# A change to a kernel

A Trainium2 kernel in Tile for eight cores. Each change is traced through the code before it is run; then its result is given, and at the end why.

## The inputs

From the reference program:

~~~python
D_MODEL = 1024
BATCH = 1
SEQ = 256
DEPTH = 1
CHUNK = 64
D_CONV = 3 * D_MODEL // 4
CONV_WIDTH = 31
D_SSM = D_MODEL // 4
SSM_GROUP = 16
N_SSM_GROUPS = D_SSM // SSM_GROUP
SSM_STATE = 64
D_IN = 2 * D_CONV + D_SSM + 2 * D_MODEL
N_EXPERTS = 32
TOP_K = 4
D_FF_EXPERT = D_MODEL
SWIGLU_LIMIT = 7.0
SWIGLU_ALPHA = 1.702
MOE_BLOCK = 256
NORM_EPS = 1e-6
kernel_name = "hybrid_conformer_s5_moe_block"
_drawn_inputs = setup_float32
def setup_float32(seed: int = 0) -> dict:
    key = jax.random.key(0)
    ks = jax.random.split(key, 32)
    f32 = jnp.float32
    L, D, G, P, H = DEPTH, D_MODEL, N_SSM_GROUPS, SSM_STATE, SSM_GROUP
    E, F = N_EXPERTS, D_FF_EXPERT
    def nrm(k, shape, scale):
        return jax.random.normal(k, shape, f32) * scale
    log_step = jax.random.uniform(ks[9], (L, G), f32, math.log(1e-3), math.log(1e-1))
    a_re = -0.5 + nrm(ks[7], (L, G, P), 0.01)
    a_im = math.pi * jnp.arange(P, dtype=f32)[None, None, :] + nrm(ks[8], (L, G, P), 0.01)
    return {
        "x": nrm(ks[0], (BATCH, SEQ, D), 1.0),
        "norm_mix_g": 1.0 + nrm(ks[1], (L, D), 0.05),
        "w_in": nrm(ks[2], (L, D, D_IN), D ** -0.5),
        "conv_w": nrm(ks[3], (L, CONV_WIDTH, D_CONV), CONV_WIDTH ** -0.5),
        "conv_b": nrm(ks[4], (L, D_CONV), 0.02),
        "conv_ln_g": 1.0 + nrm(ks[5], (L, D_CONV), 0.05),
        "conv_ln_b": nrm(ks[6], (L, D_CONV), 0.02),
        "w_conv_out": nrm(ks[10], (L, D_CONV, D), D_CONV ** -0.5),
        "ssm_a_re": a_re,
        "ssm_a_im": a_im,
        "ssm_log_step": log_step,
        "ssm_b_re": nrm(ks[11], (L, G, P, H), (2 * H) ** -0.5),
        "ssm_b_im": nrm(ks[12], (L, G, P, H), (2 * H) ** -0.5),
        "ssm_c_re": nrm(ks[13], (L, G, H, P), (2 * P) ** -0.5),
        "ssm_c_im": nrm(ks[14], (L, G, H, P), (2 * P) ** -0.5),
        "ssm_d": nrm(ks[15], (L, D_SSM), 1.0),
        "w_ssm_glu": nrm(ks[16], (L, D_SSM, D_SSM), D_SSM ** -0.5),
        "b_ssm_glu": nrm(ks[17], (L, D_SSM), 0.02),
        "w_ssm_out": nrm(ks[18], (L, D_SSM, D), D_SSM ** -0.5),
        "w_out": nrm(ks[19], (L, D, D), D ** -0.5),
        "norm_ffn_g": 1.0 + nrm(ks[20], (L, D), 0.05),
        "w_router": nrm(ks[21], (L, D, E), D ** -0.5),
        "b_router": nrm(ks[22], (L, E), 0.01),
        "w_gate_up": nrm(ks[23], (L, E, D, 2 * F), D ** -0.5),
        "b_gate_up": nrm(ks[24], (L, E, 2 * F), 0.02),
        "w_down": nrm(ks[25], (L, E, F, D), F ** -0.5),
        "b_down": nrm(ks[26], (L, E, D), 0.02),
        "norm_final_g": 1.0 + nrm(ks[27], (D,), 0.05),
    }
def setup_float32(seed=0):
    import zlib
    import numpy as np
    out = dict(_drawn_inputs(seed))
    spreads = {}
    factors = {'conv_ln_b': 2.916,
     'ssm_a_re': 64.0,
     'b_ssm_glu': 7.726,
     'b_gate_up': 5.38,
     'b_down': 6.171,
     'ssm_a_im': 2.75,
     'ssm_b_re': 4.07,
     'ssm_b_im': 5.884,
     'ssm_c_re': 3.614,
     'ssm_c_im': 3.244}
    for name, (base, spread) in spreads.items():
        noise = np.random.default_rng([zlib.crc32(name.encode()), seed]).standard_normal(out[name].shape)
        drawn = base * np.exp(spread * noise) if base else spread * noise
        out[name] = __import__('jax').numpy.asarray(drawn.astype(out[name].dtype))
    for name, factor in factors.items():
        out[name] = (out[name] * factor).astype(out[name].dtype)
    return out
def setup_inputs():
    return {k: jnp.asarray(v).astype(jnp.bfloat16) for k, v in setup_float32(0).items()}
~~~

## The kernel

This version passes the check below. Parts that the changes do not touch are left out, as marked.

~~~python
import math
import concourse.bass as bass
from concourse import mybir
BF = mybir.dt.bfloat16
F32 = mybir.dt.float32
I32 = mybir.dt.int32
ALU = mybir.AluOpType
AF = mybir.ActivationFunctionType
SYNC = mybir.DependencyInfo(mybir.DependencyClass.Sync, mybir.DependencyReason.DATA)
C = 64
CAP = 64
PASSES = -(-256 // CAP)
EPS = 1e-6
LIM = 7.0
ALPHA = 1.702
C7 = (LIM * ALPHA) / (1.0 + math.exp(-LIM * ALPHA))
GRP = [list(range(8))]
WBUFS = 62
EARLY = 62
def input_shard_spec():
    A = ("core_a", "core_b", "hbm")
    return {
        "conv_w": (None, None, A),
        "conv_b": (None, A),
        "conv_ln_g": (None, A),
        "conv_ln_b": (None, A),
        "w_conv_out": (None, None, A),
        "ssm_a_re": (None, A, None),
        "ssm_a_im": (None, A, None),
        "ssm_log_step": (None, A),
        "ssm_b_re": (None, A, None, None),
        "ssm_b_im": (None, A, None, None),
        "ssm_c_re": (None, A, None, None),
        "ssm_c_im": (None, A, None, None),
        "ssm_d": (None, A),
        "w_ssm_glu": (None, None, A),
        "b_ssm_glu": (None, A),
        "w_ssm_out": (None, None, A),
        "w_out": (None, A, None),
        "w_gate_up": (None, A, None, None),
        "b_gate_up": (None, A, None),
        "w_down": (None, A, None, None),
    }
def kernel(tc, ins, outs):
    nc = tc.nc
    V, S, G, T, SP = nc.vector, nc.scalar, nc.gpsimd, nc.tensor, nc.sync
    out = outs[0]
    def table(name):
        tc.keep_in_program_order(S.preload_act_table_set(name))
    LNEXP, SILU, GELU = "natural_log_exp_and_others", "silu_and_others", "gelu_apprx_tanh_and_others"
    with (
        tc.sbuf_pool(name="wp", bufs=WBUFS) as wp,
        tc.sbuf_pool(name="sb", bufs=1) as sb,
    ):
        p1 = tc.alloc_tile_pool(name="p1", bufs=1)
        pid_sp = nc.sync.partition_id()
        x = sb.tile([128, 2, 1024], BF, name="x", tag="x")
        S.dma_start(out=x[:], in_=ins["x"][0].rearrange("(b p) d -> p b d", b=2))
        pid_v = nc.vector.partition_id()
        identf = sb.tile([128, 128], F32, name="identf")
        G.memset(identf[:], 0.0)
        G.affine_select(out=identf[:], in_=identf[:], compare_op=ALU.not_equal, fill=1.0, base=0, pattern=[[-1, 128]], channel_multiplier=1)
        ident = sb.tile([128, 128], BF, name="ident")
        V.tensor_copy(ident[:], identf[:])
        tio = p1.tile([128, 256], F32, name="tio")
        G.iota(tio[:], pattern=[[1, 256]], base=0, channel_multiplier=0, allow_small_or_imprecise_dtypes=True)
        zb = sb.tile([128, 512], BF, name="zb")
        V.memset(zb[:], 0.0)
        lam = sb.tile([128, 3], BF, name="lam")
        for g in range(2):
            G.dma_start(out=lam[64 * g : 64 * g + 64, 0:1], in_=ins["ssm_log_step"][0, g : g + 1].partition_broadcast(64))
        S.dma_start(out=lam[:, 1:2], in_=ins["ssm_a_re"][0].rearrange("g p -> (g p)").unsqueeze(1))
        S.dma_start(out=lam[:, 2:3], in_=ins["ssm_a_im"][0].rearrange("g p -> (g p)").unsqueeze(1))
        st1 = p1.tile([40, 128], BF, name="st1")
        V.memset(st1[:], 0.0)
        st2 = p1.tile([12, 128], BF, name="st2")
# ... lines 77 to 81 left out
        win = p1.tile([128, 8, 480], BF, name="win", tag="win")
        wv = ins["w_in"][0].rearrange("(k p) f -> p k f", k=8)
        for dst, base, n in ((0, 0, 96), (96, 1536, 32), (128, 768, 96), (224, 1792, 128), (352, 2816, 128)):
            SP.dma_start(out=win[:, :, dst : dst + n], in_=wv[:, :, bass.ds(pid_sp * n + base, n)])
        bre = sb.tile([128, 2, 16], BF, name="bre")
        G.dma_start(out=bre[:, 0, :], in_=ins["ssm_b_re"][0].rearrange("g p h -> (g p) h"))
        G.dma_start(out=bre[:, 1, :], in_=ins["ssm_b_im"][0].rearrange("g p h -> (g p) h"))
        cc = sb.tile([32, 2, 64], BF, name="cc")
        G.dma_start(out=cc[:, 0, :], in_=ins["ssm_c_re"][0].rearrange("g h p -> (g h) p"))
        G.dma_start(out=cc[:, 1, :], in_=ins["ssm_c_im"][0].rearrange("g h p -> (g h) p"))
        wglu = sb.tile([128, 8, 32], BF, name="wglu")
        SP.dma_start(out=wglu[96:128, :, :], in_=ins["w_ssm_glu"][0].rearrange("(r p) f -> p r f", r=8))
        wso = sb.tile([128, 8, 128], BF, name="wso", tag="wso")
        SP.dma_start(out=wso[96:128, :, :], in_=ins["w_ssm_out"][0].rearrange("(r p) f -> p r f", r=8))
        wco = sb.tile([96, 8, 128], BF, name="wco", tag="wco")
        SP.dma_start(out=wco[:], in_=ins["w_conv_out"][0].rearrange("(r p) f -> p r f", r=8))
        wo = sb.tile([128, 1024], BF, name="wo", tag="wo")
        SP.dma_start(out=wo[:], in_=ins["w_out"][0])
        wr = sb.tile([128, 8, 32], BF, name="wr")
        SP.dma_start(out=wr[:], in_=ins["w_router"][0].rearrange("(k p) e -> p k e", k=8))
        stream = []
        def wload(src):
            t = wp.tile([128, 1024], BF, name="wt", tag="wt")
            d = SP.dma_start(out=t[:].rearrange("p (a f) -> p a f", f=src.shape[-1]) if len(src.shape) == 3 else t[:], in_=src)
            n = 4 if len(stream) < EARLY else 7
            if len(stream) >= n:
                tc.add_manual_dep(d.ins, stream[-n].ins.name, SYNC, reason="throttle")
            stream.append(d)
            return t
        def load_up(e):
            gu = ins["w_gate_up"][0, e]
            return [[wload(gu[128 * k : 128 * k + 128, 1024 * hh : 1024 * hh + 1024]) for hh in range(2)] for k in range(8)]
        def load_down(e):
            return [[wload(ins["w_down"][0, e + o, 128 * k : 128 * k + 128, :]) for o in range(2)] for k in range(8)]
        ut = sb.tile([128, 128], BF, name="ut")
        G.memset(ut[:], 0.0)
        G.affine_select(out=ut[:], in_=ut[:], compare_op=ALU.is_ge, fill=1.0, base=0, pattern=[[-1, 128]], channel_multiplier=1)
        ones = sb.tile([128, 128], BF, name="ones")
        G.memset(ones[:], 1.0)
        onef = sb.tile([128, 96], F32, name="onef")
        V.memset(onef[:], 1.0 / 96)
        one8 = sb.tile([8, 96], F32, name="one8")
        V.memset(one8[:], 0.125)
        epst = sb.tile([128, 1], F32, name="epst")
        V.memset(epst[:], EPS)
        iota = sb.tile([128, C], BF, name="iota")
        G.iota(iota[:], pattern=[[1, C]], base=0, channel_multiplier=0, allow_small_or_imprecise_dtypes=True)
        rv = sb.tile([128, 2, 1024], BF, name="rv")
        h2 = sb.tile([128, 4, 2, 256], BF, name="h2")
        gall = sb.tile([128, 2, 32], F32, name="gall")
        with (
            tc.psum_pool(name="mx", bufs=6) as mx,
            tc.psum_pool(name="mh", bufs=1) as mh,
        ):
            def bank(dt=F32, n=512):
                return mx.tile([128, n], dt, name="mxb", tag="mxb")
            pw = mh.tile([128, 512], F32, name="pw")
            def warm(n):
                for _ in range(n):
                    tc.keep_in_program_order(T.matmul(pw[:], zb[:, 0:128], zb[:], start=True, stop=True))
            warm(18)
            sm = sb.tile([128, 16], F32, name="sm")
            dt_, mag, th, den, fr, fi, t0, t1, t2 = (sm[:, i : i + 1] for i in range(9))
            c2, c2r, cs1 = sm[:, 9:11], sm[:, 11:13], sm[:, 13:15]
            lamf = sb.tile([128, 2], F32, name="lamf")
# ... lines 147 to 151 left out
            MAGIC = 12582912.0
# ... lines 153 to 158 left out
            ph = p1.tile([128, 2, 256], F32, name="ph", tag="ph")
            phr = p1.tile([128, 2, 256], F32, name="phr", tag="pz")
# ... lines 161 to 165 left out
            magb = p1.tile([128, 256], F32, name="magb")
            V.tensor_copy(magb[:], mag.to_broadcast([128, 256]))
            junk = p1.tile([128, 1024], BF, name="junk", tag="jx")
            ss = sb.tile([128, 2], F32, name="ss")
            S.activation(junk[:], x[:, 0, :], AF.Square, accum_out=ss[:, 0:1])
            junk2 = p1.tile([128, 1024], BF, name="junk2", tag="j2")
            V.scalar_tensor_tensor(junk2[:], x[:, 1, :], 1.0, x[:, 1, :], ALU.mult, ALU.mult, accum_out=ss[:, 1:2])
            rt = sb.tile([128, 2], F32, name="rt")
# ... lines 174 to 176 left out
            h = p1.tile([128, 2, 1024], BF, name="h", tag="hz")
            for b in range(2):
                V.tensor_scalar(h[:, b, :], x[:, b, :], rt[:, b : b + 1], None, ALU.mult)
            pst = bank(BF, 1024)
            T.transpose(pst[:, 0:40], st1[:, :], ident[0:40, 0:40])
            pc = sb.tile([128, 40], F32, name="pc")
            V.tensor_copy(pc[:], pst[:, 0:40])
            gmix, cw, cb = pc[:, 0:8], pc[0:96, 8:39], pc[0:96, 39:40]
            sc = p1.tile([128, 2, 256], F32, name="sc", tag="sc")
            TAU = 2 * math.pi * (1.0 - 1e-6)
            S.activation(cs1, c2, AF.Sin, scale=TAU)
            sn, cs = sc[:, 0, :], sc[:, 1, :]
            hT = p1.tile([128, 8, 256], BF, name="hT", tag="hT")
            for k in range(8):
                ph_ = bank(BF, 1024)
                for b in range(2):
                    T.transpose(ph_[:, 128 * b : 128 * b + 128], h[:, b, 128 * k : 128 * k + 128], ident[:])
                if k % 2 == 0:
                    V.tensor_scalar(hT[:, k, :], ph_[:, 0:256], gmix[:, k : k + 1], None, ALU.mult)
                else:
                    S.activation(hT[:, k, :], ph_[:, 0:256], AF.Copy, scale=gmix[:, k : k + 1])
            S.activation(sc[:], ph[:], AF.Sin, scale=TAU)
            bd = p1.tile([128, 2, 128], BF, name="bd")
# ... lines 200 to 204 left out
            for i in range(2):
                T.transpose(pbt[:, 128 * i : 128 * i + 128], bd[:, i, :], ident[:])
            bT = p1.tile([128, 256], BF, name="bT")
            V.tensor_copy(bT[96:128, :], pbt[96:128, 0:256])
            m16 = sb.tile([32, 2], F32, name="m16")
            V.reduce_sum(m16[:], identf[0:32, 0:32].rearrange("p (g i) -> p g i", g=2), axis=mybir.AxisListType.X)
            ccd = sb.tile([32, 2, 2, 64], BF, name="ccd")
# ... lines 212 to 229 left out
            for i in range(2):
                T.transpose(pct[:, 32 * i : 32 * i + 32], ccd[:, i, :, :].rearrange("p g s -> p (g s)"), ident[0:32, 0:32])
            cT = sb.tile([128, 3, 32], BF, name="cT")
            ct = sb.tile([128, 4, 32], F32, name="ct")
            V.tensor_scalar(ct[:, 0, :], pct[:, 32:64], fi, None, ALU.mult)
            V.tensor_scalar(ct[:, 1, :], pct[:, 32:64], fr, None, ALU.mult)
            V.scalar_tensor_tensor(ct[:, 2, :], pct[:, 0:32], fr, ct[:, 0, :], ALU.mult, ALU.subtract)
            V.scalar_tensor_tensor(ct[:, 3, :], pct[:, 0:32], fi, ct[:, 1, :], ALU.mult, ALU.add)
            V.tensor_copy(cT[:, 0, :], ct[:, 2, :])
            V.tensor_scalar(cT[:, 1:3, :], ct[:, 2:4, :], -1.0, None, ALU.mult)
            cwf = p1.tile([96, 31], F32, name="cwf")
            V.tensor_scalar(cwf[:], cw, 0.5, None, ALU.mult)
            cwb = p1.tile([96, 31], BF, name="cwb")
            V.tensor_copy(cwb[:], cwf[:])
            dg = p1.tile([96, 31, 96], BF, name="dg")
            for j in range(14):
                V.tensor_scalar(dg[:, j, :], ident[0:96, 0:96], cwf[:, j : j + 1], None, ALU.mult)
            G.tensor_tensor(dg[:, 14:31, :], ident[0:96, 0:96].unsqueeze(1).to_broadcast([96, 17, 96]), cwb[:, 14:31].unsqueeze(2).to_broadcast([96, 17, 96]), ALU.mult)
            G.dma_start(out=st2[9:10, 96:128], in_=ins["ssm_d"][:, :])
            G.dma_start(out=st2[8:9, 96:128], in_=ins["b_ssm_glu"][:, :])
            G.dma_start(out=st2[0:8, :], in_=ins["norm_ffn_g"][0].rearrange("(k p) -> k p", k=8))
            G.dma_start(out=st2[10:11, 0:96], in_=ins["conv_ln_g"][:, :])
            G.dma_start(out=st2[11:12, 0:96], in_=ins["conv_ln_b"][:, :])
            brt = sb.tile([32, 32], BF, name="brt")
            G.dma_start(out=brt[:], in_=ins["b_router"][0].partition_broadcast(32))
            bgr = sb.tile([64, 128], BF, name="bgr")
            G.dma_start(out=bgr[:], in_=ins["b_gate_up"][0].rearrange("e (r p) -> (e r) p", p=128))
            bdn = sb.tile([32, 1024], BF, name="bdn", tag="bdn")
            G.dma_start(out=bdn[:], in_=ins["b_down"][0])
            gf4 = sb.tile([4, 256], BF, name="gf4")
            G.dma_start(out=gf4[:], in_=ins["norm_final_g"].rearrange("(q f) -> q f", q=4))
            def proj(lo, n):
                p = bank()
                for k in range(8):
                    T.matmul(p[0:n, 0:256], win[:, k, lo : lo + n], hT[:, k, :], start=(k == 0), stop=(k == 7))
                return p
            pv = proj(0, 128)
            uT = p1.tile([128, 256], BF, name="uT")
            V.tensor_copy(uT[96:128, :], pv[96:128, 0:256])
            pg = proj(128, 96)
            tg = p1.tile([96, 256], F32, name="tg")
            S.activation(tg[:], pg[0:96, 0:256], AF.Tanh, scale=0.5)
            vp = p1.tile([96, 286], BF, name="vp")
            V.memset(vp[:, 0:30], 0.0)
            V.scalar_tensor_tensor(vp[:, 30:286], tg[:], 1.0, pv[0:96, 0:256], ALU.add, ALU.mult)
            tgc = sb.tile([128, 2, 256], F32, name="tgc")
# ... lines 276 to 279 left out
            for i in range(2):
                T.matmul(pbu[:, 256 * i : 256 * i + 256], bT[96:128, 128 * i : 128 * i + 128], uT[96:128, :], start=(i == 0), stop=True, skip_group_check=True)
            zt = p1.tile([128, 4, 256], F32, name="zt", tag="hz")
            bur, bui = pbu[:, 0:256], pbu[:, 256:512]
# ... lines 284 to 289 left out
            zz = p1.tile([128, 2, 256], F32, name="zz", tag="pz")
# ... lines 291 to 293 left out
            xz = p1.tile([128, 4, 256], BF, name="xz", tag="jx")
# ... lines 295 to 300 left out
            for j in range(31):
                T.matmul(pcv[0:96, 0:256], dg[:, j, :], vp[:, j : j + 256], start=(j == 0), stop=(j == 30))
            cvx = p1.tile([96, 2, 256], F32, name="cvx", tag="ph")
            cv, cx = cvx[:, 0, :], cvx[:, 1, :]
# ... lines 305 to 307 left out
            stt = p1.tile([1, 2, 256], F32, name="stt", tag="j2")
            V.tensor_tensor(cx, cv, pmn[0:96, 0:256], ALU.subtract)
            S.copy(stt[0:1, 0, :], pmn[0:1, 0:256])
            sqv = p1.tile([96, 256], BF, name="sqv")
# ... lines 312 to 315 left out
            pst2 = bank(BF, 1024)
            T.transpose(pst2[:, 0:12], st2[:, :], ident[0:12, 0:12])
            pc2 = sb.tile([128, 12], F32, name="pc2")
            V.tensor_copy(pc2[:], pst2[:, 0:12])
# ... lines 320 to 324 left out
            yt = p1.tile([128, 2, 256], F32, name="yt")
            ya, yf = yt[96:128, 0, :], yt[96:128, 1, :]
            V.scalar_tensor_tensor(ya, uT[96:128, :], dsk, py[96:128, 0:256], ALU.mult, ALU.add)
            yb = sb.tile([128, 256], BF, name="yb")
# ... lines 329 to 332 left out
            evy = p1.tile([128, 8, 256], BF, name="evy", tag="win")
            stg = p1.tile([8, 2, 256], F32, name="stg", tag="sc")
            with tc.collective(replica_groups=GRP, shared_outs=[evy[:], stg[:]], sems=1) as cl:
                (rs,) = cl.sems
                n2 = cl.remote_dma_broadcast_einops(evy[96:128, :, :], yb[96:128, :], remote_sem=rs, repeat="R p f -> S p R f")
# ... lines 338 to 341 left out
            pbg = bank(BF, 1024)
            T.transpose(pbg[:, 0:64], bgr[:], ident[0:64, 0:64])
            bcol = sb.tile([128, 2, 4, 8], F32, name="bcol")
            pbv = pbg[:, 0:64].rearrange("p (e h m) -> p h e m", e=4, h=2)
            V.tensor_scalar(bcol[:, 0, :, :], pbv[:, 0, :, :], ALPHA, None, ALU.mult)
            V.tensor_scalar(bcol[:, 1, :, :], pbv[:, 1, :, :], 1.0, None, ALU.add)
            sel16 = sb.tile([128, 16], F32, name="sel16")
            tc.keep_in_program_order(V.reduce_sum(sel16[:], identf[:].rearrange("p (r j) -> p j r", j=16), axis=mybir.AxisListType.X))
            selt = sb.tile([128, 2, 2, 16], BF, name="selt")
            G.memset(selt[:], 0.0)
            selx = sb.tile([128, 2, 2, 16], BF, name="selx")
            G.memset(selx[:], 0.0)
            for b in range(2):
                V.tensor_copy(selt[:, b, b, :], sel16[:])
                V.tensor_copy(selx[:, b, b, :], ident[:, bass.ds(pid_v * 16, 16)])
            sel32 = sb.tile([128, 32], F32, name="sel32")
            tc.keep_in_program_order(V.reduce_sum(sel32[:], identf[:].rearrange("p (q i) -> p i q", i=32), axis=mybir.AxisListType.X))
            blk = sb.tile([128, 4, 32], F32, name="blk")
            V.tensor_copy(blk[:], sel32[:].unsqueeze(1).to_broadcast([128, 4, 32]))
            q4 = sb.tile([4, 4, 32], BF, name="q4")
            V.tensor_copy(q4[:], ident[0:4, 0:4].unsqueeze(2).to_broadcast([4, 4, 32]))
            V.tensor_scalar(wso[96:128, :, :], wso[96:128, :, :], 0.5, None, ALU.mult)
            hb = sb.tile([128, 1], F32, name="hb")
            V.tensor_scalar(hb[96:128, :], bglu, 0.5, None, ALU.mult)
            wrg = sb.tile([128, 8, 32], F32, name="wrg")
            V.tensor_tensor(wrg[:], wr[:], gffn.unsqueeze(2).to_broadcast([128, 8, 32]), ALU.mult)
            pgf = bank()
            T.matmul(pgf[:, 0:256], q4[:].rearrange("p q i -> p (q i)"), gf4[:], start=True, stop=True)
            gfb = sb.tile([128, 256], F32, name="gfb")
            V.tensor_copy(gfb[:], pgf[:, 0:256])
            px2 = mh.tile([128, 256], F32, name="px2")
            for q in range(4):
                for b in range(2):
                    T.matmul(px2[32 * q : 32 * q + 32, :], selx[:, b, :, :].rearrange("p i b -> p (i b)"), x[:, b, 256 * q : 256 * q + 256], start=(b == 0), stop=False, skip_group_check=True)
            pmu = bank()
            T.matmul(pmu[0:96, 0:256], one8[:], stg[:, 0, :], start=True, stop=True)
            d8 = p1.tile([8, 2, 256], F32, name="d8", tag="jx")
# ... lines 379 to 383 left out
            rl = p1.tile([96, 256], F32, name="rl")
# ... lines 385 to 389 left out
            pay = sb.tile([128, 256], BF, name="pay")
            ev = p1.tile([128, 8, 256], BF, name="ev", tag="hT")
# ... lines 392 to 397 left out
            warm(14)
            with tc.collective(replica_groups=GRP, shared_outs=[ev[:]], sems=1) as cl:
                (rs,) = cl.sems
                n1 = cl.remote_dma_broadcast_einops(ev[:], pay[:], remote_sem=rs, repeat="R p f -> S p R f")
# ... lines 402 to 408 left out
            mm = p1.tile([128, 2, 256], F32, name="mm", tag="pz")
            ob1 = p1.tile([128, 2, 1024], BF, name="ob1", tag="hz")
            V.scalar_tensor_tensor(mm[:, 1, :], tgc[:, 1, :], 1.0, pys[:, 0:256], ALU.add, ALU.mult)
            V.scalar_tensor_tensor(mm[:, 0, :], tgc[:, 0, :], 1.0, pyc[:, 0:256], ALU.add, ALU.mult)
            mo = sb.tile([128, 256], BF, name="mo")
            V.tensor_tensor(mo[:], mm[:, 0, :], mm[:, 1, :], ALU.add)
            for b in range(2):
                for n in range(2):
                    pdl = bank()
                    T.matmul(pdl[:], mo[:, 128 * b : 128 * b + 128], wo[:, 512 * n : 512 * n + 512], start=True, stop=True)
                    if n == 0:
                        V.tensor_scalar(ob1[:, b, 0:512], pdl[:], 0.5, None, ALU.mult)
                    else:
                        S.mul(ob1[:, b, 512:1024], pdl[:], 0.5)
            table(LNEXP)
            warm(9)
            with tc.collective(replica_groups=GRP, shared_outs=[rv[:]], sems=1) as cl:
                (rs,) = cl.sems
                n1 = cl.remote_dma_broadcast_einops(rv[:], ob1[:], remote_sem=rs, rearrange="R (S p) b f -> S (R p) b f")
                cl.wait_inc(rs, n1, acquire=[rv[:]])
            for q in range(4):
                for b in range(2):
                    T.matmul(px2[32 * q : 32 * q + 32, :], selt[:, b, :, :].rearrange("p i b -> p (i b)"), rv[:, b, 256 * q : 256 * q + 256], start=False, stop=(b == 1), skip_group_check=True)
            x2 = sb.tile([128, 256], F32, name="x2")
            V.tensor_copy(x2[:], px2[:])
            s2 = sb.tile([128, 2], F32, name="s2")
            junkf = sb.tile([128, 256], BF, name="junkf")
            S.activation(junkf[:], px2[:], AF.Square, accum_out=s2[:, 0:1])
# ... lines 437 to 439 left out
            xT = sb.tile([128, 2, 128], F32, name="xT")
            V.tensor_copy(xT[:].rearrange("p a t -> p (a t)"), ptx[:, 0:256])
            pr = bank()
            T.matmul(pr[:, 0:1], blk[:].rearrange("p q i -> p (q i)"), s2[:, 0:1], start=True, stop=True)
            S.activation(s2[:, 1:2], pr[:, 0:1], AF.Ln, bias=epst[:], scale=1.0 / 1024)
            S.activation(s2[:, 1:2], s2[:, 1:2], AF.Exp, scale=-0.5)
            plo = bank()
            for k in range(8):
                T.matmul(plo[0:32, 0:32], xT[:, k % 2, 32 * (k // 2) : 32 * (k // 2) + 32], wrg[:, k, :], start=(k == 0), stop=(k == 7))
            hs = sb.tile([128, 256], BF, name="hs")
            lg = sb.tile([32, 3, 32], F32, name="lg")
            m8 = sb.tile([32, 8], F32, name="m8")
            nm = sb.tile([32, 2], F32, name="nm")
# ... lines 453 to 460 left out
            gs = sb.tile([32, 32], F32, name="gs")
# ... lines 462 to 464 left out
            gsT = sb.tile([32, 32], BF, name="gsT")
            V.tensor_copy(gsT[:], pgs[0:32, 0:32])
            pbd = bank()
            for q in range(4):
                T.matmul(pbd[32 * q : 32 * q + 32, 0:256], gsT[:], bdn[:, 256 * q : 256 * q + 256], start=True, stop=True, skip_group_check=True)
            V.tensor_tensor(x2[:], x2[:], pbd[:, 0:256], ALU.add)
            warm(7)
            with tc.collective(replica_groups=GRP, shared_outs=[h2[:], gall[:]], sems=1) as cl:
                (rs,) = cl.sems
                n2 = cl.remote_dma_broadcast_einops(
# ... lines 475 to 484 left out
            p3 = tc.alloc_tile_pool(name="p3", bufs=1, reuse_waits="tile")
            gt = sb.tile([128, 2, 4], F32, name="gt")
            gv = gall[:, :, bass.ds(pid_v * 4, 4)]
            mask = sb.tile([128, 2, 4], F32, name="mask")
            maskb = sb.tile([128, 2, 4], BF, name="maskb")
# ... lines 490 to 492 left out
            ppos = bank()
            T.matmul(ppos[:, 0:4], ut[:], maskb[:, 0, :], start=True, stop=True, skip_group_check=True)
            T.matmul(ppos[:, 4:8], ut[:], maskb[:, 1, :], start=False, stop=False, skip_group_check=True)
            T.matmul(ppos[:, 4:8], ones[:], maskb[:, 0, :], start=False, stop=True, skip_group_check=True)
            T.matmul(ppos[:, 8:12], ones[:], maskb[:, 0, :], start=False, stop=False, skip_group_check=True)
            T.matmul(ppos[:, 8:12], ones[:], maskb[:, 1, :], start=False, stop=True, skip_group_check=True)
            pos = sb.tile([128, 2, 4], F32, name="pos")
            V.tensor_tensor(pos[:], ppos[:, 0:8].rearrange("p (b e) -> p b e", b=2), mask[:], ALU.add)
            cnt = sb.tile([1, 1], I32, name="cnt")
            V.reduce_max(cnt[:], ppos[0:1, 8:12], axis=mybir.AxisListType.X)
            most = nc.values_load(cnt[0:1, 0:1], min_val=0, max_val=256)
        dnq = ins["w_down"][0].rearrange("e (a k p) f -> e a p k f", a=2, k=4)
        Wq = [[[wload(dnq[2 + o, a, :, :, 256 * q : 256 * q + 256]) for o in range(2)] for a in range(2)] for q in range(4)]
        with (
            tc.psum_pool(name="ac", bufs=1, reuse_waits="tile") as ac,
            tc.psum_pool(name="ro", bufs=1, reuse_waits="tile") as ro,
        ):
            def rb(i, dt=F32, n=512):
                return ro.tile([128, n], dt, name=f"rb{i}", tag=f"rb{i}")
            acc = [[ac.tile([128, 512], F32, name=f"acc{b}{n}") for n in range(2)] for b in range(2)]
            P = p3.tile([128, 2, 4, C], BF, name="P")
            Pg = p3.tile([128, 2, 4, C], BF, name="Pg")
            xs = p3.tile([128, 8, 4 * C], BF, name="xs", tag="xs")
            def dispatch(banks, P, xs, pos):
                for b in range(2):
                    for e in range(4):
                        V.tensor_scalar(P[:, b, e, :], iota[:], pos[:, b, e : e + 1], None, ALU.is_equal)
                for k in range(8):
                    px = rb(banks[k % len(banks)])
                    for b in range(2):
                        T.matmul(
                            px[:, 0 : 4 * C],
                            h2[:, k // 2, b, 128 * (k % 2) : 128 * (k % 2) + 128],
                            P[:, b, :, :].rearrange("p e c -> p (e c)"),
                            start=(b == 0),
                            stop=(b == 1),
                        )
                    if k % 2 == 0:
                        V.tensor_scalar(xs[:, k, :], px[:, 0 : 4 * C], gffn[:, k : k + 1], None, ALU.mult)
                    else:
                        S.activation(xs[:, k, :], px[:, 0 : 4 * C], AF.Copy, scale=gffn[:, k : k + 1])
            def gates(pos):
                tc.keep_in_program_order(V.tensor_copy(gt[:], gt[:]))
                for b in range(2):
                    for e in range(4):
                        V.tensor_scalar(Pg[:, b, e, :], iota[:], pos[:, b, e : e + 1], gt[:, b, e : e + 1], ALU.is_equal, ALU.mult)
            def turn(dst, pg_):
                for i in range(2):
                    for b in range(2):
                        T.transpose(pg_[:, 256 * i + 128 * b : 256 * i + 128 * b + 128], Pg[:, b, 2 * i : 2 * i + 2, :].rearrange("p e c -> p (e c)"), ident[:])
                V.tensor_copy(dst[:].rearrange("p i b t -> p (i b t)"), pg_[:, 0:512])
            sil = [p3.tile([128, 8 * C], F32, name=f"sil{i}") for i in range(2)]
            lin = [p3.tile([128, 8 * C], F32, name=f"lin{i}") for i in range(2)]
            ysb = [p3.tile([128, 1024], BF, name=f"ysb{i}") for i in range(2)]
            act = [p3.tile([128, 8, C], BF, name=f"act{i}") for i in range(4)]
            Gt = p3.tile([128, 2, 2, 128], BF, name="Gt")
            def activate(ph_, bias, i, dst):
                V.tensor_tensor(
                    lin[i][:].rearrange("p (m c) -> p m c", m=8),
                    ph_[1][:].rearrange("p (m c) -> p m c", m=8),
                    bias[:, 1, :].unsqueeze(2).to_broadcast([128, 8, C]),
                    ALU.add,
                )
                for m in range(8):
                    S.activation(sil[i][:, C * m : C * m + C], ph_[0][:, C * m : C * m + C], AF.Silu, bias=bias[:, 0, m : m + 1], scale=ALPHA)
                V.tensor_scalar(lin[i][:], lin[i][:], 1.0 - LIM, 1.0 + LIM, ALU.max, ALU.min)
                V.scalar_tensor_tensor(dst[:].rearrange("p m c -> p (m c)"), sil[i][:], C7, lin[i][:], ALU.min, ALU.mult)
            def up(e, weight, dst):
                ph_ = [rb(2 * (e % 2)), rb(2 * (e % 2) + 1)]
                for k in range(8):
                    for hh in range(2):
                        w = weight(k, hh)
                        for m in range(8):
                            T.matmul(
                                ph_[hh][:, C * m : C * m + C],
                                w[:, 128 * m : 128 * m + 128],
                                xs[:, k, C * e : C * e + C],
                                start=(k == 0 and m == 0),
                                stop=(k == 7),
                                skip_group_check=True,
                            )
                activate(ph_, bcol[:, :, e, :], e % 2, dst)
            def combine(gsel, i, y):
                for n in range(2):
                    for b in range(2):
                        T.matmul(acc[b][n][:], gsel[:, i, b, :], y[:, 512 * n : 512 * n + 512], start=False, stop=False, skip_group_check=True)
            def evac(py_, y):
                V.tensor_scalar(y[:, 0:512], py_[0][:], 1.0 / ALPHA, None, ALU.mult)
                S.mul(y[:, 512:1024], py_[1][:], 1.0 / ALPHA)
            yT = p3.tile([128, 1024], BF, name="yT")
            def down(py_, weight, acts, ks):
                for k in ks:
                    for o in range(2):
                        w = weight(k, o)
                        for m in range(8):
                            T.matmul(
                                py_[m // 4][:, 128 * (m % 4) + C * o : 128 * (m % 4) + C * o + C],
                                w[:, 128 * m : 128 * m + 128],
                                acts[o][:, k, :],
                                start=(k == 0 and o == 0 and m % 4 == 0),
                                stop=(k == 7),
                                skip_group_check=True,
                            )
            def down_turn(y, pt):
                for m in range(8):
                    T.transpose(pt[:, 128 * m : 128 * m + 128], yT[:, 128 * m : 128 * m + 128], ident[:])
                V.tensor_copy(y[:, 0:512], pt[:, 0:512])
                S.copy(y[:, 512:1024], pt[:, 512:1024])
            def zero(t, first):
                T.matmul(t[:], zb[:, 0:128], zb[:], start=first, stop=not first, skip_group_check=True)
            def main_up(e):
                up(e, lambda k, hh: Wu[e][k][hh], act[e])
            for b in range(2):
                for n in range(2):
                    zero(acc[b][n], True)
            dispatch((0, 1, 2, 3), P, xs, pos)
            with tc.If(most > CAP):
                posx = p3.tile([128, 2, 4], F32, name="posx")
                V.tensor_copy(posx[:], pos[:])
                Px = p3.tile([128, 2, 4, C], BF, name="Px")
                xx = sb.tile([128, 8, 4 * C], BF, name="xx", tag="x")
                Gx = p3.tile([128, 2, 2, 128], BF, name="Gx")
                gsel = p3.tile([128, 1, 2, 128], BF, name="gsel")
                xe = p3.tile([128, 8, C], BF, name="xe")
                xk = p3.tile([128, 1, C], BF, name="xk")
                be = p3.tile([128, 2, 1, 8], F32, name="be")
                actx = [p3.tile([128, 8, C], BF, name=f"actx{i}") for i in range(2)]
                ak = [p3.tile([128, 1, C], BF, name=f"ak{i}") for i in range(2)]
                def again(src, j):
                    t = sb.tile([128, 1024], BF, name="ow", tag=("wo", "bdn")[j])
                    SP.dma_start(out=t[:], in_=src)
                    return t
                with tc.For_i(0, PASSES - 1):
                    V.tensor_scalar(posx[:], posx[:], float(CAP), None, ALU.subtract)
                    dispatch((2, 3), Px, xx, posx)
                    gates(posx)
                    turn(Gx, rb(2, BF, 1024))
                    with tc.For_i(0, 2) as i:
                        V.tensor_copy(gsel[:], Gx[:, bass.ds(i, 1), :, :])
                        for o in range(2):
                            V.tensor_copy(xe[:], xx[:, :, bass.ds(i * (2 * C) + o * C, C)])
                            V.tensor_copy(be[:], bcol[:, :, bass.ds(i * 2 + o, 1), :])
                            ph_ = [rb(2), rb(3)]
                            for hh in range(2):
                                zero(ph_[hh], True)
                            with tc.For_i(0, 8) as k:
                                V.tensor_copy(xk[:], xe[:, bass.ds(k, 1), :])
                                for hh in range(2):
                                    w = again(ins["w_gate_up"][0, bass.ds(i * 2 + o, 1), bass.ds(k * 128, 128), 1024 * hh : 1024 * hh + 1024].rearrange("e p f -> (e p) f"), hh)
                                    for m in range(8):
                                        T.matmul(ph_[hh][:, C * m : C * m + C], w[:, 128 * m : 128 * m + 128], xk[:, 0, :], start=False, stop=False, skip_group_check=True)
                            for hh in range(2):
                                zero(ph_[hh], False)
                            activate(ph_, be[:, :, 0, :], 0, actx[o])
                        py_ = [rb(2), rb(3)]
                        for n in range(2):
                            zero(py_[n], True)
                        with tc.For_i(0, 8) as k:
                            for o in range(2):
                                V.tensor_copy(ak[o][:], actx[o][:, bass.ds(k, 1), :])
                                w = again(ins["w_down"][0, bass.ds(i * 2 + o, 1), bass.ds(k * 128, 128), :].rearrange("e p f -> (e p) f"), o)
                                for n in range(2):
                                    T.matmul(py_[n][C * o : C * o + C, :], ak[o][:, 0, :], w[:, 512 * n : 512 * n + 512], start=False, stop=False, skip_group_check=True)
                        for n in range(2):
                            zero(py_[n], False)
                        evac(py_, ysb[0])
                        combine(gsel, 0, ysb[0])
            main_up(0)
            gates(pos)
            main_up(1)
            main_up(2)
            main_up(3)
            ob = p3.tile([128, 4, 2, 256], BF, name="ob", tag="xs")
            yTq = [p3.tile([128, 256], BF, name=f"yTq{i}") for i in range(2)]
            rq = [p3.tile([128, 2, 256], BF, name=f"rq{q}") for q in range(4)]
            y3 = ysb[1][:].rearrange("p (q f) -> p q f", q=4)
            with tc.collective(replica_groups=GRP, shared_outs=[t[:] for t in rq], sems=4) as cl:
                incs = []
                def quarter(q):
                    pq = rb(2)
                    for k in range(8):
                        for o in range(2):
                            for m in range(2):
                                T.matmul(
                                    pq[:, 128 * m + C * o : 128 * m + C * o + C],
                                    Wq[q][k // 4][o][:, 256 * (k % 4) + 128 * m : 256 * (k % 4) + 128 * m + 128],
                                    act[2 + o][:, k, :],
                                    start=(k == 0 and o == 0 and m == 0),
                                    stop=(k == 7),
                                    skip_group_check=True,
                                )
                    yq = yTq[q % 2]
                    V.tensor_scalar(yq[:], pq[:, 0:256], 1.0 / ALPHA, None, ALU.mult)
                    return yq
                def quarter_turn(q, yq):
                    pt = rb(3, BF, 1024)
                    for m in range(2):
                        T.transpose(pt[:, 128 * m : 128 * m + 128], yq[:, 128 * m : 128 * m + 128], ident[:])
                    V.tensor_copy(y3[:, q, :], pt[:, 0:256])
                def last_quarter(q):
                    pq = rb(2)
                    for k in range(8):
                        for o in range(2):
                            T.matmul(
                                pq[C * o : C * o + C, 0:256],
                                act[2 + o][:, k, :],
                                Wq[q][k // 4][o][:, 256 * (k % 4) : 256 * (k % 4) + 256],
                                start=(k == 0),
                                stop=(k == 7),
                                skip_group_check=True,
                            )
                    V.tensor_scalar(y3[:, q, :], pq[:, 0:256], 1.0 / ALPHA, None, ALU.mult)
                def send(q):
                    cs_ = slice(256 * (q % 2), 256 * (q % 2) + 256)
                    for b in range(2):
                        T.matmul(acc[b][q // 2][:, cs_], Gt[:, 1, b, :], y3[:, q, :], start=False, stop=True, skip_group_check=True)
                    V.tensor_copy(ob[:, q, 0, :], acc[0][q // 2][:, cs_])
                    S.copy(ob[:, q, 1, :], acc[1][q // 2][:, cs_])
                    incs.append(cl.remote_dma_broadcast_einops(rq[q][:], ob[:, q, :, :], remote_sem=cl.sems[q], rearrange="R (S p) b f -> S (R p) b f"))
                pd = [rb(0), rb(1)]
                down(pd, lambda k, o: Wd[k][o], act[0:2], range(8))
                evac(pd, yT)
                turn(Gt, rb(3, BF, 1024))
                table(LNEXP)
                yq = quarter(0)
                down_turn(ysb[0], rb(3, BF, 1024))
                combine(Gt, 0, ysb[0])
                quarter_turn(0, yq)
                send(0)
                for q in range(1, 3):
                    yq = quarter(q)
                    quarter_turn(q, yq)
                    send(q)
                px3 = rb(0)
                T.matmul(px3[:, 0:256], identf[:], x2[:], start=True, stop=False, skip_group_check=True)
                last_quarter(3)
                send(3)
                for q in range(4):
                    cl.wait_inc(cl.sems[q], incs[q], acquire=[rq[q][:]])
            for q in range(4):
                for b in range(2):
                    T.matmul(px3[32 * q : 32 * q + 32, 0:256], selt[:, b, :, :].rearrange("p i b -> p (i b)"), rq[q][:, b, :], start=False, stop=(b == 1), skip_group_check=True)
            s3 = sb.tile([128, 2], F32, name="s3")
            S.activation(junkf[:], px3[:, 0:256], AF.Square, accum_out=s3[:, 0:1])
            V.tensor_tensor(x2[:], px3[:, 0:256], gfb[:], ALU.mult)
            pr = rb(1)
            T.matmul(pr[:, 0:1], blk[:].rearrange("p q i -> p (q i)"), s3[:, 0:1], start=True, stop=True)
            S.activation(s3[:, 1:2], pr[:, 0:1], AF.Ln, bias=epst[:], scale=1.0 / 1024)
            S.activation(s3[:, 1:2], s3[:, 1:2], AF.Exp, scale=-0.5)
            fin = sb.tile([128, 256], BF, name="fin")
            V.tensor_scalar(fin[:], x2[:], s3[:, 1:2], None, ALU.mult)
            fall = [sb.tile([128, 2, 2, 256], BF, name=f"fall{i}", tag=("wso", "wco")[i]) for i in range(2)]
            with tc.collective(replica_groups=GRP, shared_outs=[t[:] for t in fall], sems=2) as cl:
                incs = [
                    cl.remote_dma_broadcast_einops(
                        fall[i][:].rearrange("p q b j -> p (q b) j"),
                        fin[64 * i : 64 * i + 64, :].rearrange_multi_partition("(a p) j -> a p j", p=16),
# ... lines 750 to 756 left out
            for i in range(2):
                for b in range(2):
                    (SP if b == 0 else S).dma_start(
                        out=out[0, 128 * b : 128 * b + 128, 512 * i : 512 * i + 512].rearrange("p (q j) -> p q j", q=2), in_=fall[i][:, :, b, :]
                    )
        p3.release()
~~~

## The check

Each version is built for the chip and then run in the instruction-level simulator with its race detector on. The run must end, and the outputs must be finite and agree with the reference within bounds. A version can fail by a data race, a semaphore race, a deadlock, NaN or inf, wrong values, a read of memory that it has not written, or a refusal by the build. The simulator fills memory that was never written with NaN and refuses most reads of bytes that still belong to an earlier tile. Tile gives a tile its slot at its first write; tiles of one tag take their slots in the order in which the code first writes them, while other ready work may be reordered; a deadlock over slots is found when the kernel is built.

## Change 1, to the kernel above

~~~diff
--- before.py
+++ after.py
@@ -15,7 +15,7 @@
 ALPHA = 1.702
 C7 = (LIM * ALPHA) / (1.0 + math.exp(-LIM * ALPHA))
 GRP = [list(range(8))]
-WBUFS = 62
+WBUFS = 66
 EARLY = 62
 def input_shard_spec():
     A = ("core_a", "core_b", "hbm")
@@ -126,7 +126,6 @@
         V.memset(epst[:], EPS)
         iota = sb.tile([128, C], BF, name="iota")
         G.iota(iota[:], pattern=[[1, C]], base=0, channel_multiplier=0, allow_small_or_imprecise_dtypes=True)
-        rv = sb.tile([128, 2, 1024], BF, name="rv")
         h2 = sb.tile([128, 4, 2, 256], BF, name="h2")
         gall = sb.tile([128, 2, 32], F32, name="gall")
         with (
@@ -241,7 +240,7 @@
             V.tensor_scalar(cwf[:], cw, 0.5, None, ALU.mult)
             cwb = p1.tile([96, 31], BF, name="cwb")
             V.tensor_copy(cwb[:], cwf[:])
-            dg = p1.tile([96, 31, 96], BF, name="dg")
+            dg = p1.tile([96, 31, 96], BF, name="dg", tag="dg")
             for j in range(14):
                 V.tensor_scalar(dg[:, j, :], ident[0:96, 0:96], cwf[:, j : j + 1], None, ALU.mult)
             G.tensor_tensor(dg[:, 14:31, :], ident[0:96, 0:96].unsqueeze(1).to_broadcast([96, 17, 96]), cwb[:, 14:31].unsqueeze(2).to_broadcast([96, 17, 96]), ALU.mult)
@@ -422,6 +421,7 @@
                         S.mul(ob1[:, b, 512:1024], pdl[:], 0.5)
             table(LNEXP)
             warm(9)
+            rv = p1.tile([128, 2, 1024], BF, name="rv", tag="dg")
             with tc.collective(replica_groups=GRP, shared_outs=[rv[:]], sems=1) as cl:
                 (rs,) = cl.sems
                 n1 = cl.remote_dma_broadcast_einops(rv[:], ob1[:], remote_sem=rs, rearrange="R (S p) b f -> S (R p) b f")
@@ -616,7 +616,8 @@
                 xe = p3.tile([128, 8, C], BF, name="xe")
                 xk = p3.tile([128, 1, C], BF, name="xk")
                 be = p3.tile([128, 2, 1, 8], F32, name="be")
-                actx = [p3.tile([128, 8, C], BF, name=f"actx{i}") for i in range(2)]
+                ax = p3.tile([128, 8, C], BF, name="ax")
+                actx = p3.tile([128, 4, 8, C], BF, name="actx")
                 ak = [p3.tile([128, 1, C], BF, name=f"ak{i}") for i in range(2)]
                 def again(src, j):
                     t = sb.tile([128, 1024], BF, name="ow", tag=("wo", "bdn")[j])
@@ -627,29 +628,30 @@
                     dispatch((2, 3), Px, xx, posx)
                     gates(posx)
                     turn(Gx, rb(2, BF, 1024))
+                    with tc.For_i(0, 4) as e:
+                        V.tensor_copy(xe[:], xx[:, :, bass.ds(e * C, C)])
+                        V.tensor_copy(be[:], bcol[:, :, bass.ds(e, 1), :])
+                        ph_ = [rb(2), rb(3)]
+                        for hh in range(2):
+                            zero(ph_[hh], True)
+                        with tc.For_i(0, 8) as k:
+                            V.tensor_copy(xk[:], xe[:, bass.ds(k, 1), :])
+                            for hh in range(2):
+                                w = again(ins["w_gate_up"][0, bass.ds(e, 1), bass.ds(k * 128, 128), 1024 * hh : 1024 * hh + 1024].rearrange("e p f -> (e p) f"), hh)
+                                for m in range(8):
+                                    T.matmul(ph_[hh][:, C * m : C * m + C], w[:, 128 * m : 128 * m + 128], xk[:, 0, :], start=False, stop=False, skip_group_check=True)
+                        for hh in range(2):
+                            zero(ph_[hh], False)
+                        activate(ph_, be[:, :, 0, :], 0, ax)
+                        V.tensor_copy(actx[:, bass.ds(e, 1), :, :], ax[:].unsqueeze(1))
                     with tc.For_i(0, 2) as i:
                         V.tensor_copy(gsel[:], Gx[:, bass.ds(i, 1), :, :])
-                        for o in range(2):
-                            V.tensor_copy(xe[:], xx[:, :, bass.ds(i * (2 * C) + o * C, C)])
-                            V.tensor_copy(be[:], bcol[:, :, bass.ds(i * 2 + o, 1), :])
-                            ph_ = [rb(2), rb(3)]
-                            for hh in range(2):
-                                zero(ph_[hh], True)
-                            with tc.For_i(0, 8) as k:
-                                V.tensor_copy(xk[:], xe[:, bass.ds(k, 1), :])
-                                for hh in range(2):
-                                    w = again(ins["w_gate_up"][0, bass.ds(i * 2 + o, 1), bass.ds(k * 128, 128), 1024 * hh : 1024 * hh + 1024].rearrange("e p f -> (e p) f"), hh)
-                                    for m in range(8):
-                                        T.matmul(ph_[hh][:, C * m : C * m + C], w[:, 128 * m : 128 * m + 128], xk[:, 0, :], start=False, stop=False, skip_group_check=True)
-                            for hh in range(2):
-                                zero(ph_[hh], False)
-                            activate(ph_, be[:, :, 0, :], 0, actx[o])
                         py_ = [rb(2), rb(3)]
                         for n in range(2):
                             zero(py_[n], True)
                         with tc.For_i(0, 8) as k:
                             for o in range(2):
-                                V.tensor_copy(ak[o][:], actx[o][:, bass.ds(k, 1), :])
+                                V.tensor_copy(ak[o][:], actx[:, bass.ds(i * 2 + o, 1), bass.ds(k, 1), :].rearrange("p e k c -> p (e k) c"))
                                 w = again(ins["w_down"][0, bass.ds(i * 2 + o, 1), bass.ds(k * 128, 128), :].rearrange("e p f -> (e p) f"), o)
                                 for n in range(2):
                                     T.matmul(py_[n][C * o : C * o + C, :], ak[o][:, 0, :], w[:, 512 * n : 512 * n + 512], start=False, stop=False, skip_group_check=True)
@@ -690,14 +692,30 @@
                         T.transpose(pt[:, 128 * m : 128 * m + 128], yq[:, 128 * m : 128 * m + 128], ident[:])
                     V.tensor_copy(y3[:, q, :], pt[:, 0:256])
                 def last_quarter(q):
+                    ph_ = rb(0)
+                    for k in range(4):
+                        for o in range(2):
+                            for m in range(2):
+                                T.matmul(
+                                    ph_[:, 128 * m + C * o : 128 * m + C * o + C],
+                                    Wq[q][0][o][:, 256 * k + 128 * m : 256 * k + 128 * m + 128],
+                                    act[2 + o][:, k, :],
+                                    start=(k == 0 and o == 0 and m == 0),
+                                    stop=(k == 3),
+                                    skip_group_check=True,
+                                )
+                    yq = yTq[q % 2]
+                    V.tensor_copy(yq[:], ph_[:, 0:256])
                     pq = rb(2)
-                    for k in range(8):
+                    for m in range(2):
+                        T.matmul(pq[:, 128 * m : 128 * m + 128], yq[:, 128 * m : 128 * m + 128], ident[:], start=(m == 0), stop=False, skip_group_check=True)
+                    for k in range(4, 8):
                         for o in range(2):
                             T.matmul(
                                 pq[C * o : C * o + C, 0:256],
                                 act[2 + o][:, k, :],
-                                Wq[q][k // 4][o][:, 256 * (k % 4) : 256 * (k % 4) + 256],
-                                start=(k == 0),
+                                Wq[q][1][o][:, 256 * (k - 4) : 256 * (k - 4) + 256],
+                                start=False,
                                 stop=(k == 7),
                                 skip_group_check=True,
                             )
@@ -723,7 +741,7 @@
                     yq = quarter(q)
                     quarter_turn(q, yq)
                     send(q)
-                px3 = rb(0)
+                px3 = rb(1)
                 T.matmul(px3[:, 0:256], identf[:], x2[:], start=True, stop=False, skip_group_check=True)
                 last_quarter(3)
                 send(3)
@@ -735,7 +753,7 @@
             s3 = sb.tile([128, 2], F32, name="s3")
             S.activation(junkf[:], px3[:, 0:256], AF.Square, accum_out=s3[:, 0:1])
             V.tensor_tensor(x2[:], px3[:, 0:256], gfb[:], ALU.mult)
-            pr = rb(1)
+            pr = rb(0)
             T.matmul(pr[:, 0:1], blk[:].rearrange("p q i -> p (q i)"), s3[:, 0:1], start=True, stop=True)
             S.activation(s3[:, 1:2], pr[:, 0:1], AF.Ln, bias=epst[:], scale=1.0 / 1024)
             S.activation(s3[:, 1:2], s3[:, 1:2], AF.Exp, scale=-0.5)
~~~

### Trace

1. The diff, hunk by hunk.
 - `WBUFS` 62 to 66: pool `wp`, four more slots of 2048 B per partition. `EARLY` stays 62.
 - `rv` leaves `sb` (4096 B); it is made in `p1` under tag `dg`, just before its collective.
 - `dg` gets the explicit tag `dg`.
 - Overflow block: `actx` becomes one tile [128,4,8,64], and `ax` [128,8,64] is new.
 - The up projection becomes its own `For_i(0, 4)`, ahead of the `For_i(0, 2)` for down and combine.
 - `last_quarter`: k=0..3 accumulate transposed in bank tag `rb0`, go through `yTq[1]`, and enter `pq` (`rb2`) by an identity matmul; k=4..7 are added there.
 - `px3` moves from `rb0` to `rb1`, and the last `pr` from `rb1` to `rb0`.

2. Does SBUF still hold everything? Bytes per partition: `wp` 66 × 2048 = 135168. The printed `sb` tiles, rounded up to 32 B, without `rv`: constants, `x`, weights and `iota` 14848; `h2` and `gall` 4352 (19200); `sm` to `ct` 1568 (20768); `brt`, `bgr`, `bdn`, `gf4` 2880 (23648); `tgc`, `pc2`, `yb` 2624 (26272); `bcol` to `gfb` 3552 (29824); `pay` to `gsT` 4768 (34592); the rest 704 (35296). Sum with `wp`: 170464.
 Printed `p1` tags: `tio`, `st1`, `st2`, `win` 9216; `ph`, `pz`, `magb` 5120; `jx`, `j2`, `hz` 8192; `sc`, `hT`, `bd`, `bT` 7168; `cwf`, `cwb` 192; `dg` 31·96·2 = 5952; `uT`, `tg`, `vp`, `sqv` 2624; `yt`, `rl` 3072. Sum 41536. Total 212000. The Trainium skill's page "SBUF — State Buffer" leaves about 208 KiB usable, or 212992 B: 992 B remain. The old total was 207904. The left-out lines may hold further small tiles; the printed ones fit.

3. Does `p3` grow past that? `P`, `Pg`, `xs` 6144; `sil`, `lin`, `ysb`, `act` 16384; `Gt`, `yT` 3072; `posx` to `be` 3808; `ax` 1024, `actx` 4096, `ak` 256; `yTq`, `rq` 5120. Sum 39904, below the 41536 of `p1`. The `p1` peak sets the total.

4. Can more weight slots deadlock? Load 62 formerly needed slot 0 back; now loads 62 to 65 take fresh slots and load 66 reuses slot 0. The throttle `stream[-n]` only names earlier loads on the same queue, so no wait points forward. Slot waits only become fewer.

5. `rv` in `dg`'s slot: 2·1024·2 = 4096 B in 5952 B. Could a peer's DMA land while this core's convolution still reads `dg`? The readers are `T.matmul(pcv[0:96, 0:256], dg[:, j, :], ...)`, j=0..30. The write is `cl.remote_dma_broadcast_einops(rv[:], ob1[:], ...)` inside `tc.collective(... shared_outs=[rv[:]])`. A collective has ready signals that its peers wait for, and `shared_outs` names `rv`, whose slot carries the release dependency on all accessors of `dg`. There is a data path as well: `ob1` needs `mo`, thus `pyc`, which lies downstream of the convolution's broadcast. That path alone would order a peer only if all its inputs came from this core; each peer does need this core's contribution to the earlier exchanges. The reuse is therefore ordered.

6. Is `p1` still alive for `rv`? Its last readers are the `px2` matmuls with `rv[:, b, 256 * q : ...]`. Between the making of `rv` and those reads all lines are printed and none releases the pool. The release itself is in left-out lines, and `p3` with `reuse_waits="tile"` comes later. Addresses match across cores since all run one program. Bytes: `cl.wait_inc(rs, n1, acquire=[rv[:]])` precedes the reads.

7. Overflow loop by hand. e=0: `xe` takes `xx[:, :, 0:64]`, `be` takes `bcol[:, :, 0:1, :]`, weights are expert 0, and `ax` is copied to `actx[:, 0:1]`, shapes [128,1,8,64] on both sides. e=2: columns 128:192, formerly i=1, o=0, the same. e=3: columns 192:256. The down loop reads `actx[:, bass.ds(i * 2 + o, 1), bass.ds(k, 1), :]`; i=0, o=1, k=0 is expert 1; i=1, o=1, k=7 is expert 3, chunk 7. All four entries are written before the first `i` trip, so nothing unwritten is read.

8. Is the rearrange `"p e k c -> p (e k) c"` legal, strides being 512 and 64? Both counts are 1, so no step is taken. The weight view `"e p f -> (e p) f"` merges a size-1 outer dim whose stride likewise does not match. Result [128,1,64], equal to `ak[o][:]`; dim 0 is still the partition.

9. PSUM in the loop: `turn(Gx, rb(2, ...))` ends with a copy; `ph_` takes `rb2`, `rb3`; `zero(..., True)` starts each bank, matmuls add with `start=False`, and `activate` reads. Next trip, the zero overwrites after the back-edge barrier. `py_` then takes the same tags after the last `activate`. Accumulators `acc` lie elsewhere. The names `e` and `ph_` rebound here are parameters or locals in the helpers, so `main_up` is unaffected.

10. `last_quarter(3)`, first half. The slot `rb0` last held `pd[0]`, read by `evac`. First matmul k=0, o=0, m=0 clears the bank's bits; m=1 and o=1 write other columns, find clear bits and overwrite; k=1..3 add. Row is feature, column is 128m + 64o + c. `V.tensor_copy(yq[:], ph_[:, 0:256])` reads all 256 columns, all written. `yTq[1]` was last read by `quarter_turn(1, ...)`, ordered by Tile.

11. Second half: `pq[:, 128m:128m+128]` gets `yq` block m transposed through `ident`: row 64o + c, column feature 128m + f. That is the layout of `pq[C * o : C * o + C, 0:256]`. Does m=1, with `start=False`, keep m=0? m=0's `first_mm` clears the bank in all four quadrants, then sets its columns; m=1's are clear, so it overwrites and sets. k=4..7 then add, as the Trainium skill's page "PSUM — Partial Sum Buffer" states for set bits. They overlap both blocks, so dependencies put them after. Operands are bf16 with an fp32 output. `Wq[q][1][o][:, 256 * (k - 4) ...]` equals the old index for k=4..7.

12. Scale: the half sum is copied unscaled, and 1/ALPHA comes once at `y3`. One extra bf16 rounding of a partial sum, like the rounding in `quarter`; it cannot matter much.

13. `px3` in `rb1`: previous holder `pd[1]`, evacuated. It stays open with `stop=False` until the `rq` matmuls; the final `pr` now takes `rb0`, after `yq`'s copy. Had either stayed, `ph_` would have collided with the live `px3`; the swap keeps them apart.

14. Weighing: no certain fault appears. The riskiest access is the remote write of `rv` over `dg`, closed by `shared_outs=[rv[:]]` and the slot's release. The remaining doubt is space, 992 B with some tile lines unseen. Forecast: the build accepts it and the values agree.

Verdict before the run: it passes the check (chance of passing: 83 in 100).

### Result

The version passed the check.

## Why change 1 passed

A near version was refused by the build:

~~~text
ValueError: Not enough space for pool "p1" with 40.5625 kb per partition, max_allocated=0 in MemoryType.SB. There was 37.375 kb per partition left
Pool allocated at kernel.py:65
~~~

From that version to this one:

~~~diff
--- before.py
+++ after.py
@@ -127,5 +127,4 @@
         iota = sb.tile([128, C], BF, name="iota")
         G.iota(iota[:], pattern=[[1, C]], base=0, channel_multiplier=0, allow_small_or_imprecise_dtypes=True)
-        rv = sb.tile([128, 2, 1024], BF, name="rv", tag="rv")
         h2 = sb.tile([128, 4, 2, 256], BF, name="h2")
         gall = sb.tile([128, 2, 32], F32, name="gall")
@@ -242,5 +241,5 @@
             cwb = p1.tile([96, 31], BF, name="cwb")
             V.tensor_copy(cwb[:], cwf[:])
-            dg = p1.tile([96, 31, 96], BF, name="dg")
+            dg = p1.tile([96, 31, 96], BF, name="dg", tag="dg")
             for j in range(14):
                 V.tensor_scalar(dg[:, j, :], ident[0:96, 0:96], cwf[:, j : j + 1], None, ALU.mult)
@@ -423,4 +422,5 @@
             table(LNEXP)
             warm(9)
+            rv = p1.tile([128, 2, 1024], BF, name="rv", tag="dg")
             with tc.collective(replica_groups=GRP, shared_outs=[rv[:]], sems=1) as cl:
                 (rs,) = cl.sems
@@ -618,5 +618,5 @@
                 be = p3.tile([128, 2, 1, 8], F32, name="be")
                 ax = p3.tile([128, 8, C], BF, name="ax")
-                actx = sb.tile([128, 4, 8, C], BF, name="actx", tag="rv")
+                actx = p3.tile([128, 4, 8, C], BF, name="actx")
                 ak = [p3.tile([128, 1, C], BF, name=f"ak{i}") for i in range(2)]
                 def again(src, j):
~~~

SBUF space is where this could most easily have broken. `WBUFS = 66` adds 4 · 2048 = 8192 B per partition.

The near version kept `rv` in `sb` under tag `rv`, with `actx` sharing that slot. The build refused it: `p1` asks for 40.5625 kb = 41536 B and 37.375 kb = 38272 B was left, 3264 B short.

The line that keeps this version right is `rv = p1.tile([128, 2, 1024], BF, name="rv", tag="dg")`. `rv` needs 4096 B, and `dg` already holds 31·96·2 = 5952 B, so `p1` does not grow; as `actx` leaves tag `rv` too, `sb` loses 4096 B. Then 42368 B is left for 41536 B, a margin of 832 B. `actx` moves to `p3`, whose printed tiles sum to 39904 B, below `p1`.

The rule is the message's: a pool must fit in what the other pools leave. That tiles of one tag share slots sized to the largest is Tile's rule.

Sharing makes the peers' pushes land where the convolution read `dg`. `shared_outs=[rv[:]]` puts `rv` under the collective's ready signals, which likely order this. There is also a data path: a peer's `ob1` follows exchanges that need this core's earlier results. The detector reported no race; that settles nothing about the chip.

The trace in hindsight. The forecast was right. Step 2 decided it: its `p1` sum of 41536 B is exactly the message's 40.5625 kb.

Step 2, "992 B remain": 38272 + 4096 − 41536 = 832 B. The difference is 160 B; the page's 208 KiB is only "about".

Step 5, "only if all its inputs came from this core": one needed input from this core is enough.

Step 13, "Had either stayed, `ph_` would have collided": true of `px3` only. A `pr` left in `rb1` would have followed the last reads of `px3` there and not met `ph_` (not run).

The pass settles the space doubt. Step 6 left the release of `p1` to unseen lines; step 5 partly rests on unseen lines between the convolution and the exchanges.

To carry over. When a change adds weight slots and pays by moving a collective's buffer into another tile's tag, add up the pools in bytes, and check that the old tile's last reads are ordered before the peers' writes.
